# A change to a kernel

A Trainium2 kernel in raw Bass. Each change is traced through the code before it is run; then its result is given, and at the end why.

## The inputs

From the reference program:

~~~python
D_MODEL = 1024
BATCH = 1
SEQ = 512
DEPTH = 2
N_A = DEPTH // 2
N_B = DEPTH - N_A
N_HEADS = 16
HEAD_DIM = D_MODEL // N_HEADS
CONV_W = 3
D_FF = 2816
Q_BLOCK = 128
EPS = 1e-6
DEPTH_2 = 1
GLA_HEADS = 4
GLA_DK = D_MODEL // 2 // GLA_HEADS
GLA_DV = D_MODEL // GLA_HEADS
GLA_QK_W = GLA_HEADS * GLA_DK
GLA_V_W = GLA_HEADS * GLA_DV
GLA_GATE_RANK = 16
GLA_GATE_NORMALIZER = 16.0
GLA_LOG_GATE_MIN = -0.5
GLA_CHUNK = 64
SWA_HEADS = 8
SWA_KV_HEADS = 2
SWA_HEAD_DIM = 128
SWA_Q_W = SWA_HEADS * SWA_HEAD_DIM
SWA_KV_W = SWA_KV_HEADS * SWA_HEAD_DIM
SWA_WINDOW = 128
SWA_BLOCK = 128
ROPE_THETA = 10000.0
D_FF_2 = -(-8 * D_MODEL // (3 * 256)) * 256
NORM_EPS = 1e-6
IN_SPLITS = (GLA_QK_W, GLA_QK_W, GLA_V_W, GLA_V_W, GLA_GATE_RANK, GLA_GATE_RANK,
             SWA_Q_W, SWA_KV_W, SWA_KV_W, D_MODEL, D_MODEL)
D_IN = sum(IN_SPLITS)
_drawn_inputs = setup_inputs
def setup_inputs(seed=0):
    out = dict(first_inputs(seed))
    for name, value in second_inputs(seed + 1).items():
        if name != "x":
            out[name + "_2"] = value
    return out
def setup_inputs(seed=0):
    import zlib
    import numpy as np
    out = dict(_drawn_inputs(seed))
    spreads = {}
    factors = {'attn_norm': 2.751,
     'ffn_norm': 4.208,
     'kv_norm': 8.0,
     'k_norm': 8.0,
     'q_norm': 8.0,
     'norm_mix_g_2': 4.615,
     'gla_gate_bias_fwd_2': 8.0,
     'gla_gate_up_bwd_2': 2.685,
     'gla_gate_bias_bwd_2': 64.0,
     'gla_out_norm_g_2': 27.096,
     'swa_q_norm_g_2': 23.423,
     'swa_k_norm_g_2': 23.124,
     'swa_sinks_2': 8.0,
     'norm_ffn_g_2': 16.435}
    for name, (base, spread) in spreads.items():
        noise = np.random.default_rng([zlib.crc32(name.encode()), seed]).standard_normal(out[name].shape)
        drawn = base * np.exp(spread * noise) if base else spread * noise
        out[name] = __import__('jax').numpy.asarray(drawn.astype(out[name].dtype))
    for name, factor in factors.items():
        out[name] = (out[name] * factor).astype(out[name].dtype)
    return out
~~~

## The kernel

This version passes the check below. Parts that the changes do not touch are left out, as marked.

~~~python
from contextlib import ExitStack
import numpy as np
import concourse.bass as bass
from concourse import mybir
F32 = mybir.dt.float32
F32R = mybir.dt.float32r
BF16 = mybir.dt.bfloat16
ACT = mybir.ActivationFunctionType
ALU = mybir.AluOpType
AX = mybir.AxisListType
P = 128
S = 512
D = 1024
KT = D // P
TB = S // P
FF = 2816
FT = FF // P
EPS = 1e-6
NEG = -1e30
HEADS = 16
HD = D // HEADS
PAIRS = HEADS // 2
# ... lines 23 to 42 left out
    def __init__(self, stream, ring, iters, units, first=0):
        self.first = first
# ... lines 45 to 54 left out
    def unit(self, i, j):
        return i * self.U + (self.base + j)
    def slot(self, j):
        return (j + self.first) % self.ring
# ... lines 59 to 67 left out
        self.engine, self.sem = engine, sem
# ... lines 69 to 84 left out
    def link(self, ins):
        self.n += 1
        ins.then_inc(self.sem, 1)
        self.engine.wait_ge(self.sem, self.value())
def loop(engine, iters, body, steps=None, start=0):
# ... lines 90 to 103 left out
def build(nc, T, out):
    with ExitStack() as ctx:
        sems = {}
        def sem(name):
            if name not in sems:
                sems[name] = ctx.enter_context(nc.semaphore(name))
            return sems[name]
        LINE = 512
        pos = [(nc.sbuf_base + 31) // 32 * 32]
        def at(name, shape, dt, offset=None):
            size = int(np.prod(shape[1:])) * (2 if dt == BF16 else 4)
            if offset is None:
                offset = pos[0]
                pos[0] += (size + 31) // 32 * 32
            return nc.alloc_sbuf_tensor_at(name, shape, dt, offset=offset)
        IDF = at("IDF", [P, P], F32)
        ONE = at("ONE", [P, P], F32)
        TINY = at("TINY", [P, 80], F32)
        MASKW = at("MASKW", [P, 3 * P], BF16)
        MUPPER, MCAUSAL = MASKW[:, 0:P], MASKW[:, 2 * P:3 * P]
        PRM = at("PRM", [P, N_PRM], F32)
# ... lines 125 to 135 left out
        XH = at("XH", [P, KT, S], F32R)
        XL = at("XL", [P, KT, S], F32R)
# ... lines 138 to 142 left out
        RING = at("RING", [P, 4, 2, KT, P], F32R)
        WH, WL = [RING[:, s, 0] for s in range(4)], [RING[:, s, 1] for s in range(4)]
        W_at = [None] * 10
        W = [None] * 10
# ... lines 147 to 149 left out
        BIG = pos[0]
        KB = 1024
# ... lines 152 to 156 left out
        XIN = at("XIN", [P, TB, D], F32, BIG)
        PROW = at("PROW", [P, 3, P], F32, BIG + 16 * KB)
        CST = at("CST", [P, C_GF], F32, BIG + 18 * KB)
# ... lines 160 to 163 left out
        XSS, XR, XRR = [TINY[:, c:c + TB] for c in (48, 52, 56)]
# ... lines 165 to 168 left out
        X2H = at("X2H", [P, KT, S], F32R, BIG)
        X2L = at("X2L", [P, KT, S], F32R, BIG + 16 * KB)
# ... lines 171 to 177 stand in the diff
        PROB = [[at(f"PROB{h}{q}", [P, (q + 1) * P], F32, BIG + (72 + 5 * h) * KB + (0, 512, 1536, 3072)[q])
                 for q in range(TB)] for h in range(2)]
        PT = [[at(f"PT{h}{j}", [P, (TB - j) * P], F32, (W_at[3 + 3 * h], W_at[4 + 3 * h], W_at[5] + 1024 * h,
                                                        W_at[4 + 3 * h] + 1536)[j]) if j != 2 else None for j in range(TB)] for h in range(2)]
        PT2 = at("PT2", [P, S], F32, W_at[5])
# ... lines 183 to 198 stand in the diff
            return ((3 + h, 0), (5 + h, 0), (7, h * 2 * P), (5 + h, 3 * P))[j]
        YGH = at("YGH", [P, KT, S], F32R, BIG)
        YGL = at("YGL", [P, KT, S], F32R, BIG + 16 * KB)
# ... lines 202 to 207 left out
        VG = [at(f"VG{k}", [P, TB, 2 * P], F32, BIG + (68, 52)[k] * KB) for k in range(2)]
        QS = [at(f"QS{k}", [P, S], F32, BIG + (72, 56)[k] * KB) for k in range(2)]
        KS = [at(f"KS{k}", [P, S], F32, BIG + (74, 58)[k] * KB) for k in range(2)]
        ON = at("ON", [P, TB, 2 * P], F32, BIG + 60 * KB)
        SD = [at(f"SD{d}", [P, NCH - 1, 2 * P], F32, BIG + (76 + 3 * d) * KB) for d in range(2)]
        SC = at("SC", [P, S], F32, BIG + 83 * KB)
        KTF = at("KTF", [P, S], F32, BIG + 85 * KB)
        QD = [at(f"QD{d}", [P, S], F32, W_at[3 + d]) for d in range(2)]
        KI = [at(f"KI{d}", [P, S], F32, W_at[5 + d]) for d in range(2)]
        KTT = [at(f"KTT{d}", [P, S], F32, W_at[7 + d]) for d in range(2)]
# ... lines 218 to 256 left out
        PS = ctx.enter_context(nc.psum_tensor("PS", [P, 8, S], F32))
# ... lines 258 to 261 left out
        def wphase(ring, iters, units, first=0):
            return WeightPhase(stream, ring, iters, units, first)
# ... lines 264 to 268 left out
        kvf, qg, b_out = rows(T["w_kvf"]), rows(T["b_w_qg"][0]), rows(T["b_w_out"][0])
# ... lines 270 to 272 left out
        def ffn_phases(l):
# ... lines 274 to 279 left out
            return wphase(4, FT // 2, u), wphase(3, KT // 2, d)
        ph = {}
        ph["mix"] = wphase(3, KT, [(a_in, 0, KT, col(D)), (a_in, 0, KT, col(2 * D)), (a_in, 0, KT, col(0))])
        ph["mix_out"] = wphase(4, 2, square_units(a_out))
        ph["up0"], ph["down0"] = ffn_phases(0)
# ... lines 285 to 292 stand in the diff
        def columns(w, *starts):
            return [(w, 0, KT, lambda i, c=c: c) for c in starts]
        ph["gla"] = wphase(4, 1, [u for i in range(GH) for u in columns(
            w_in, G_Q + i * P, G_K + i * P, G_V + 2 * i * P, G_V + (2 * i + 1) * P, G_R + 2 * i * P, G_R + (2 * i + 1) * P)])
        ph["ga"] = wphase(4, 1, columns(w_in, *[GA + m * P for m in range(5)]))
        SWA_DOUBLES = (S_K, S_Q, S_Q + 2 * P, S_V, S_Q + 4 * P, S_Q + 6 * P)
        ph["swa"] = wphase(4, 1, columns(w_in, *[c + u * P for c in SWA_DOUBLES for u in range(2)]), first=2)
# ... lines 300 to 307 left out
        high_done, split_done, unit_done = sem("weights_high"), sem("weights_split"), sem("unit_done")
# ... lines 309 to 315 left out
        ORDER = {0: 0, 1: 1, 2: 2, 3: 3, 4: 4, 5: 5}
# ... lines 317 to 397 left out
        def _(pe):
            def unit(p, i, j, bank, xh, xl, first=True, last=True, ready=None):
                pe.wait_ge(split_done, p.unit(i, j) + 1)
                s, (_, k0, nk, _) = p.slot(j), p.units[j]
                for k in range(nk):
                    if ready:
                        pe.wait_ge(ready[0], ready[2] + ready[1] * (k0 + k + 1))
                    o = PS[:, bank, :]
                    pe.matmul(o, WH[s][:, k, :], xh[:, k0 + k, :], start=first and k == 0, stop=False)
                    pe.matmul(o, WH[s][:, k, :], xl[:, k0 + k, :], start=False, stop=False)
                    mm = pe.matmul(o, WL[s][:, k, :], xh[:, k0 + k, :], start=False, stop=last and k == nk - 1)
                mm.then_inc(unit_done, 1)
# ... lines 410 to 472 left out
                         [(sem("ffn_a"), (l + 1) * FT), (sem("ffn_g"), (l + 1) * FT)])
# ... lines 474 to 480 stand in the diff
                kf, qf = KQF[0][p % 2], KQF[1][p % 2]
                def product_of(h, q):
                    n, r = (q + 1) * P, slice(HD * h, HD * h + HD)
# ... lines 484 to 486 left out
                product_of(0, 3).then_inc(sem("scores_a3"), 1)
                product_of(1, 3).then_inc(sem("scores_b3"), 1)
                product_of(0, 1).then_inc(sem("scores_a1"), 1)
                product_of(1, 2)
                product_of(0, 2)
                pe.wait_ge(sem("scores_a1"), p + 1)
                product_of(1, 1)
                product_of(0, 0).then_inc(sem("scores_rest"), 1)
                product_of(1, 0).then_inc(sem("scores_rest"), 1)
            def turn(p):
                for h in range(2):
                    pe.wait_ge(sem("prob"), (2 * p + h + 1) * TB)
                    for j in (0, 1, 3, 2):
                        bank, c = prob_place(h, j)
                        for q in range(j, TB):
                            tr = pe.transpose(PS[:, bank, c + (q - j) * P:c + (q - j + 1) * P],
                                              PROB[h][q][:, j * P:(j + 1) * P], IDF[:, :])
# ... lines 504 to 511 stand in the diff
                pe.wait_ge(sem("pt_a"), 3 * (p + 1))
                pe.wait_ge(sem("pt_b"), 3 * (p + 1))
                pe.wait_ge(sem("pt_2"), p + 1)
                for j in range(TB):
                    for h in range(2):
# ... lines 517 to 556 stand in the diff
                    mm.then_inc(sem("half_done"), 1)
            def gate_half(n, half):
                p, bank = ph["late"], n % 2
                s = p.slot(n)
# ... lines 561 to 567 stand in the diff
                    o = PS[:, bank, :]
                    pe.matmul(o, WH[s][:, k, :], XH[:, k, :], start=k == 0, stop=False)
                    pe.matmul(o, WH[s][:, k, :], XL[:, k, :], start=False, stop=False)
                    mm = pe.matmul(o, WL[s][:, k, :], XH[:, k, :], start=False, stop=k == KT - 1)
                if half:
                    mm.then_inc(unit_done, 1)
            def narrow_products(n, ready):
                pe.wait_ge(sem("narrow"), ready)
                for k in range(KT):
                    pe.wait_ge(sem("resid"), tiles(n) + k + 1)
                    r = k % 4 * NC
                    mm = pe.matmul(PS[r:r + NC, 4, :], NAR[:, k, :], XT[:, k, :], start=k < 4, stop=k >= 4,
                                   skip_group_check=True)
                    if k >= 4:
                        mm.then_inc(sem("narrow_sum"), 1)
# ... lines 583 to 585 left out
            def attention():
                p = ph["gate"]
                narrow_products(1, 1)
                unit(p, 0, 0, 0, XH, XL, ready=(sem("xld"), 1, scaled(1)))
                row_sums(1)
                unit(p, 0, 1, 1, XH, XL)
                unit(p, 0, 2, 2, XH, XL)
                fold(W[1][:, 0:S], 2)
                pe.wait_ge(sem("narrow"), 2)
                for t in range(TB):
                    tr = pe.transpose(PS[:, 5, t * P:(t + 1) * P], W[0][:, t * P:(t + 1) * P], IDF[:, :])
# ... lines 597 to 648 stand in the diff
            def half_unit(p, j, half, bank, xh, xl, free=None, ready=None):
                s, o = p.slot(j), PS[:, bank, :]
                if half == 0:
                    pe.wait_ge(split_done, p.unit(0, j) + 1)
                    if free:
                        pe.wait_ge(*free)
                for k in range(4 * half, 4 * half + 4):
# ... lines 656 to 659 left out
                    mm = pe.matmul(o, WL[s][:, k, :], xh[:, k, :], start=False, stop=k == KT - 1)
                if half:
                    mm.then_inc(unit_done, 1)
            def token_block(p, j, t, half_sem, free, bank=0):
                s = p.slot(j)
                if t == 0:
                    pe.wait_ge(split_done, p.unit(0, j + 1) + 1)
# ... lines 667 to 670 left out
                for k in range(KT):
                    pe.matmul(o, XH[:, k, c], RING[:, s:s + 2, 0, k, :], start=k == 0, stop=False)
                    pe.matmul(o, XH[:, k, c], RING[:, s:s + 2, 1, k, :], start=False, stop=False)
                    mm = pe.matmul(o, XL[:, k, c], RING[:, s:s + 2, 0, k, :], start=False, stop=k == KT - 1)
# ... lines 675 to 694 left out
                        pe.wait_ge(sem("token_scale"), 2)
# ... lines 696 to 1003 left out
        def _(act):
            steps = Steps(act, sem("act_step"))
            link = steps.link
            def rsqrt(v, r, rr, ready, value, done):
                act.wait_ge(ready, value)
                link(act.activation(r, v, ACT.Ln))
                link(act.activation(r, r, ACT.Exp, scale=-0.5))
                act.activation(rr, r, ACT.Square).then_inc(done, 1)
            def norm(n):
                rsqrt(W[4][:, 0:S], W[5][:, 0:S], W[6][:, 0:S], sem("nv"), ORDER[n] + 2, sem("nrr"))
            def residual(n, iters, tpi, gains):
                def body(i):
                    for t in range(tpi):
# ... lines 1017 to 1023 left out
                        act.activation(W[2 + t % 2][:, 0:S], tile(XT, m), ACT.Square).then_inc(sem("sq"), 1)
                        for xh, _, row in gains:
                            act.activation(tile(xh, m), tile(XT, m), ACT.Copy,
                                           scale=column(PRM, m + row)).then_inc(sem("xhd"), 1)
                if gains:
                    loop(act, iters, body, steps)
            def ffn(l, n, conv, gains):
                norm(n)
                def body(i):
                    for q in range(2):
# ... lines 1034 to 1037 left out
                        act.wait_ge(sem("ffn_h"), m + l * FT + 1)
                        act.wait_ge(sem("prm_ready"), 4)
# ... lines 1040 to 1079 stand in the diff
                    act.wait_ge(sem("score_max"), p * NS + k + 1)
                    pr, c = PROB[h][q][:, :], 4 * h + q
                    act.activation(pr, pr, ACT.Exp, bias=NEGM[:, c:c + 1], scale=-1.0,
                                   accum_out=RS[:, c:c + 1]).then_inc(sem("exp"), 1)
            def scale_probs(p, h):
                act.wait_ge(sem("sums_inverted"), 2 * p + h + 1)
                for head, q in SOFT:
                    if head == h:
                        c = 4 * h + q
                        act.activation(PROB[h][q][:, :], PROB[h][q][:, :], ACT.Copy,
                                       scale=RINV[:, c:c + 1]).then_inc(sem("prob"), 1)
            def turned_probs(p):
                if p > 0:
                    act.wait_ge(sem("weighed"), p * 2 * TB)
                for j, done in ((0, 1), (1, 3), (3, 3)):
                    act.wait_ge(sem("prob_t"), 2 * p * TB + done)
                    bank, c = prob_place(0, j)
                    act.copy(PT[0][j][:, :], PS[:, bank, c:c + (TB - j) * P]).then_inc(sem("pt_a"), 1)
                act.wait_ge(sem("prob_t"), 2 * (p + 1) * TB)
                act.copy(PT2[:, :], PS[:, 7, :]).then_inc(sem("pt_2"), 1)
            def load_cums(p):
                for h in range(2):
                    if p > 0:
                        act.wait_ge(sem("score_max"), (p - 1) * NS + NS - 1 + h)
                    act.dma_start(CUM[h], cums[2 * p + h, :].partition_broadcast(P)).then_inc(sem("cums_loaded"), 16)
            def high_out(m):
# ... lines 1106 to 1108 left out
                    act.wait_ge(sem("o_read"), m + 1)
                if m == 0:
                    act.wait_ge(unit_done, ph["quads"].unit(0, 23) + 1)
                act.copy(OH[:, m, :], OF[:, m, :]).then_inc(sem("o_high"), 1)
            def sigmoid(n):
                to = [OF[:, m, :] for m in (0, 1, 2, 3, 6, 7)] + [t[:, :] for t in SGT]
                act.wait_ge(sem("g_evicted"), n + 1)
                act.activation(to[n], to[n], ACT.Sigmoid).then_inc(sem("gate"), 1)
            def attention():
                act.wait_ge(sem("resid"), tiles(1) + KT)
                for m in range(KT):
                    act.activation(X2H[:, m, :], XT[:, m, :], ACT.Copy,
                                   scale=PRM[:, R_KV + m:R_KV + m + 1]).then_inc(sem("x2_high"), 1)
                norm(1)
                sigmoid(0)
                sigmoid(1)
                act.wait_ge(sem("fg_z"), 1)
                link(act.activation(W[2][:, 0:S], W[1][:, 0:S], ACT.Abs))
                link(act.activation(W[2][:, 0:S], W[2][:, 0:S], ACT.Exp, scale=-1.0))
                act.activation(W[2][:, 0:S], W[2][:, 0:S], ACT.Ln, bias=ONEC).then_inc(sem("fg_sp"), 1)
                sigmoid(2)
                sigmoid(3)
# ... lines 1131 to 1186 stand in the diff
                            high_out(m)
            def gla_gates(first, last):
                for k in range(first, last):
# ... lines 1190 to 1193 left out
                    link(act.activation(sp, ZC[k][:, :], ACT.Abs))
# ... lines 1195 to 1382 left out
            rsqrt(XSS, XR, XRR, sem("nv"), 1, sem("nrr"))
# ... lines 1384 to 1405 left out
        def _(dve):
            steps = Steps(dve, sem("dve_step"))
            link = steps.link
            def newton(v, r, rr, ready, value, out_, signal=None):
                dve.wait_ge(ready, value)
                link(dve.scalar_tensor_tensor(v, v, -0.5, rr, ALU.mult, ALU.mult))
                ins = dve.scalar_tensor_tensor(out_, v, 1.5, r, ALU.add, ALU.mult)
                if signal is None:
                    link(ins)
                else:
                    ins.then_inc(signal, 1)
            def norm(n, between=None):
                dve.wait_ge(sem("nsum"), ORDER[n] + 2)
                dve.tensor_scalar(W[4][:, 0:S], PS[:, 7, :], 1.0 / D, EPS, ALU.mult, ALU.add).then_inc(sem("nv"), 1)
                if between:
                    between()
                newton(W[4][:, 0:S], W[5][:, 0:S], W[6][:, 0:S], sem("nrr"), ORDER[n] + 2, W[0][:, 0:S])
# ... lines 1423 to 1488 left out
            def scores_max(p, first, last):
# ... lines 1490 to 1494 left out
                for k in range(first, last):
# ... lines 1496 to 1498 left out
                        dve.wait_ge(sem(("scores_a3", "scores_b3")[k]), p + 1)
                    else:
                        dve.wait_ge(sem("scores_rest"), 2 * (p + 1))
                    dve.wait_ge(sem("cum_masked"), NS * p + k + 1)
                    bank, at_ = score_place(h, q)
                    dve.tensor_tensor_reduce(PROB[h][q][:, :], PS[:, bank, at_:at_ + n], CUM[h][:, 0:n], -1.0, 3.0e38,
                                             ALU.add, ALU.min, NEGM[:, c:c + 1]).then_inc(sem("score_max"), 1)
# ... lines 1506 to 1508 left out
            def invert_sums(p, h):
                dve.wait_ge(sem("exp"), p * NS + NS - 1 + h)
                dve.reciprocal(RINV[:, 4 * h:4 * h + 4], RS[:, 4 * h:4 * h + 4]).then_inc(sem("sums_inverted"), 1)
            def turned_probs(p):
                if p > 0:
                    dve.wait_ge(sem("weighed"), p * 2 * TB)
                for j, done in ((0, 1), (1, 3), (3, 3)):
# ... lines 1516 to 1538 stand in the diff
                    ins = dve.tensor_copy(OF[:, p, :], PS[:, 2, :])
                else:
                    dve.wait_ge(sem("gate"), p + 1 if p < 4 else p - 1)
                    ins = dve.tensor_tensor(OF[:, p, :], PS[:, 2, :], OF[:, p, :], ALU.mult)
                ins.then_inc(sem("o_read"), 1)
            def take_gate(n):
                to = [OF[:, m, :] for m in (0, 1, 2, 3, 6, 7)] + [t[:, :] for t in SGT]
                if n < 4:
                    dve.wait_ge(unit_done, ph["gate"].unit(0, n) + 1)
                else:
                    dve.wait_ge(unit_done, ph["late"].unit(0, n - 4) + 1)
                dve.tensor_tensor(to[n], PS[:, n if n < 4 else n % 2, :], W[0][:, 0:S], ALU.mult).then_inc(sem("g_evicted"), 1)
            def late_gate(m):
                dve.wait_ge(sem("gate"), 3 + m)
                dve.wait_ge(sem("o_read"), m + 1)
                dve.tensor_tensor(OF[:, m, :], OF[:, m, :], SGT[m - 4][:, :], ALU.mult).then_inc(sem("o_gated"), 1)
            def low_out(m):
                dve.wait_ge(sem("o_high"), m + 1)
                dve.tensor_tensor(OL[:, m, :], OF[:, m, :], OH[:, m, :].bitcast(F32), ALU.subtract).then_inc(sem("o_low"), 1)
            def attention():
                def second_low(first, last):
                    for m in range(first, last):
                        dve.wait_ge(sem("x2_high"), m + 1)
# ... lines 1562 to 1622 stand in the diff
                        late_gate(5)
# ... lines 1624 to 1632 left out
            def cumulate(k):
# ... lines 1634 to 1638 left out
                dve.tensor_tensor_scan(o, RESET[:, :], lg, 0.0, ALU.mult, ALU.add).then_inc(sem("g_cum"), 1)
# ... lines 1640 to 1722 left out
                dve.scalar_tensor_tensor(EPS_R3, EPS_R3, EPS, EPS_R3, ALU.mult, ALU.mult).then_inc(sem("token_scale"), 1)
# ... lines 1724 to 1959 left out
            dve.tensor_scalar(XSS, XSS, 1.0 / D, EPS, ALU.mult, ALU.add).then_inc(sem("nv"), 1)
# ... lines 1961 to 2054 left out
    half = P // 2
# ... lines 2056 to 2073 left out
~~~

## The check

Each version is built for the chip and then run in the instruction-level simulator with its race detector on. The run must end, and the outputs must be finite and agree with the reference within bounds. A version can fail by a data race, a semaphore race, a deadlock, NaN or inf, wrong values, a read of memory that it has not written, or a refusal by the build. The simulator fills memory that was never written with NaN and refuses most reads of bytes that still belong to an earlier tile.

## Change 1, to the kernel above

~~~diff
--- before.py
+++ after.py
@@ -171,7 +171,12 @@
         OH = at("OH", [P, KT, S], F32R, BIG)
         OL = at("OL", [P, KT, S], F32R, BIG + 16 * KB)
         OF = at("OF", [P, KT, S], F32, BIG + 32 * KB)
-        KQN = [at(n, [P, TB, 2 * P], F32, BIG + (48 + 4 * k) * KB) for k, n in enumerate(("KN", "QN"))]
+        HSQ = at("HSQ", [P, S], F32, BIG + 48 * KB)
+        HSQH = at("HSQH", [P, S], F32R, BIG + 50 * KB)
+        HSQL = at("HSQL", [P, S], F32R, BIG + 52 * KB)
+        EPSF = at("EPSF", [P, S], F32, BIG + 54 * KB)
+        ONE64 = at("ONE64", [P, P], F32R, BIG + 84 * KB)
+        HRRF = at("HRRF", [P, S], F32, BIG + 86 * KB)
         KQF = [[at(f"{n}{b}", [P, S], F32, BIG + (56 + 4 * k + 2 * b) * KB) for b in range(2)]
                for k, n in enumerate(("KF", "QF"))]
         VF = [at(f"VF{b}", [P, TB, 2 * P], F32, BIG + (64 + 4 * b) * KB) for b in range(2)]
@@ -183,16 +188,13 @@
         for h in range(2):
             PT[h][2] = PT2[:, h * 2 * P:(h + 1) * 2 * P]
         SGT = [at(f"SGT{k}", [P, S], F32, BIG + (82 + 2 * k) * KB) for k in range(2)]
-        SQT = W[2][:, 0:S]
+        HVF, HRF = W[1][:, 0:S], W[2][:, 0:S]
         NAR = at("NAR", [P, KT, NC], F32, W_at[7])
         FOLD = at("FOLD", [P, P], F32, W_at[7] + KB)
         CUM = [W[8][:, 0:S], W[9][:, 0:S]]
         RT, EPS_R = TINY[:, 0:TB], TINY[:, TB:2 * TB]
-        VAR, HR, HRR = [TINY[:, 8 * (k + 1):8 * (k + 2)].rearrange("p (t h) -> p t h", t=2) for k in range(3)]
         SOFT = [(h, q) for q in (3, 2, 1, 0) for h in range(2)]
         NS = len(SOFT)
-        def chunk_index(n):
-            return 4 * (n // 6) + n % 6
         def score_place(h, q):
             return ((5 + h, 3 * P), (7, h * 2 * P), (5 + h, 0), (3 + h, 0))[q]
         def prob_place(h, j):
@@ -285,8 +287,16 @@
         G_FIRST = [0, 1, 2, 3]
         G_LAST = [6, 7, 4, 5]
         ph["gate"] = wphase(4, 1, [(qg, 0, KT, lambda i, m=m: D + m * P) for m in G_FIRST])
-        ph["quads"] = wphase(4, 1, [(w, 0, KT, lambda i, c=c + (2 * n + u) * P: c) for n in range(4)
-                                    for w, c in ((kvf, 0), (qg, 0), (kvf, D)) for u in range(2)])
+        HEAD_UNITS = [("k", 0), ("q", 0), ("v", 0), ("v", 1), ("k", 1)]
+        for p in range(PAIRS - 1):
+            if p % 2 == 0:
+                HEAD_UNITS += [("q", p + 1), ("k", p + 2), ("q", p + 2)] if p < PAIRS - 2 else [("q", p + 1)]
+            else:
+                HEAD_UNITS += [("v", p + 1), ("v", p + 2), ("k", p + 2)]
+        ph["quads"] = wphase(4, 1, [(qg if part == "q" else kvf, 0, KT, lambda i, c=(D if part == "v" else 0) + m * P: c)
+                                    for part, m in HEAD_UNITS])
+        def head_unit(part, m):
+            return HEAD_UNITS.index((part, m))
         ph["late"] = wphase(4, 1, [(qg, 0, KT, lambda i, m=m: D + m * P) for m in G_LAST])
         ph["attn_out"] = wphase(4, 2, square_units(b_out))
         ph["up1"], ph["down1"] = ffn_phases(1)
@@ -474,7 +484,9 @@
             def scores(p):
                 pe.wait_ge(sem("k_feature"), p + 1)
                 pe.wait_ge(sem("q_feature"), p + 1)
-                if p > 0:
+                if p == 0:
+                    pe.wait_ge(sem("v_ready"), 2)
+                else:
                     pe.wait_ge(sem("pt_a"), 3 * p)
                     pe.wait_ge(sem("pt_b"), 3 * p)
                     pe.wait_ge(sem("pt_2"), p)
@@ -504,8 +516,8 @@
                         tr.then_inc(sem("prob_t"), 1)
             def weigh(p):
                 pe.wait_ge(sem("v_ready"), 2 * (p // 2 + 1))
-                if p < PAIRS - 1:
-                    pe.wait_ge(sem("q_feature"), p + 2)
+                if p == 0:
+                    pe.wait_ge(sem("g_evicted"), 3)
                 else:
                     pe.wait_ge(sem("o_read"), p)
                 v = VF[p // 2 % 2]
@@ -517,40 +529,48 @@
                         c = (p % 2 * 2 + h) * HD
                         pe.matmul(PS[HD * h:HD * h + HD, 2, j * P:S], v[:, j, c:c + HD], PT[h][j][:, :], start=j == 0,
                                   stop=j == TB - 1, skip_group_check=True).then_inc(sem("weighed"), 1)
-            def feature_major(k, p):
-                quad, pair = divmod(p, 2)
-                pe.wait_ge(sem(("k_normed", "q_normed")[k]), 2 * (quad + 1))
-                if k == 0:
-                    if p >= 2:
-                        pe.wait_ge(sem("o_read"), p - 1)
+            def head_half(n, half):
+                p, bank = ph["quads"], n % 2
+                j = head_unit("kq"[bank], n // 2)
+                s = p.slot(j)
+                if half == 0:
+                    pe.wait_ge(split_done, p.unit(0, j) + 1)
+                    if n < 2:
+                        pe.wait_ge(sem("g_evicted"), n + 1)
+                    elif n < 4 or n % 4 < 2:
+                        pe.wait_ge(sem("var"), n - 1)
                     else:
-                        pe.wait_ge(sem("g_evicted"), 4)
-                else:
-                    pe.wait_ge(sem("k_feature"), p + 1)
-                for t in range(TB):
-                    tr = pe.transpose(PS[:, 2, t * P:(t + 1) * P], KQN[k][:, t, pair * P:(pair + 1) * P], IDF[:, :])
-                tr.then_inc(sem(("k_turned", "q_turned")[k]), 1)
-            def token_piece(quad, part, t):
+                        pe.wait_ge(sem("v_ready"), (n + 1) // 2)
+                xh, xl = (X2H, X2L) if bank == 0 else (XH, XL)
+                for k in range(4 * half, 4 * half + 4):
+                    o = PS[:, bank, :]
+                    pe.matmul(o, WH[s][:, k, :], xh[:, k, :], start=k == 0, stop=False)
+                    pe.matmul(o, WH[s][:, k, :], xl[:, k, :], start=False, stop=False)
+                    mm = pe.matmul(o, WL[s][:, k, :], xh[:, k, :], start=False, stop=k == KT - 1)
+                if half:
+                    mm.then_inc(unit_done, 1)
+            def head_sums(n):
+                pe.wait_ge(sem("sq_split"), 2 * n + 2)
+                pe.matmul(PS[:, n % 2, :], ONE64[:, :], HSQH[:, :], start=True, stop=False)
+                pe.matmul(PS[:, n % 2, :], ONE64[:, :], HSQL[:, :], start=False, stop=True).then_inc(sem("sq_sum"), 1)
+            def value_piece(quad, t):
                 p = ph["quads"]
-                j = quad * 6 + part * 2
+                j = head_unit("v", 2 * quad)
                 s = p.slot(j)
-                xh, xl = (XH, XL) if part == 1 else (X2H, X2L)
-                bank, half = t // 2, t % 2
+                bank, half = (3 if quad == 0 else 0) + t // 2, t % 2
                 if t == 0:
                     pe.wait_ge(split_done, p.unit(0, j + 1) + 1)
                 if half == 0:
-                    n = quad * 3 + part
-                    if n == 0:
-                        pe.wait_ge(sem("g_evicted"), 1 + bank)
-                    else:
-                        quad_, part_ = divmod(n - 1, 3)
-                        pe.wait_ge(sem(("k_normed", "q_normed", "v_ready")[part_]), 2 * quad_ + bank + 1)
+                    if quad > 0:
+                        pe.wait_ge(sem("var"), 4 * quad + 1 + bank)
+                    elif t == 0:
+                        pe.wait_ge(sem("g_evicted"), 4)
                 o = PS[:, bank, half * 2 * P:(half + 1) * 2 * P].rearrange("p (a n) -> p a n", a=2)
                 for k in range(KT):
                     c = slice(t * P, (t + 1) * P)
-                    pe.matmul(o, xh[:, k, c], RING[:, s:s + 2, 0, k, :], start=k == 0, stop=False)
-                    pe.matmul(o, xh[:, k, c], RING[:, s:s + 2, 1, k, :], start=False, stop=False)
-                    mm = pe.matmul(o, xl[:, k, c], RING[:, s:s + 2, 0, k, :], start=False, stop=k == KT - 1)
+                    pe.matmul(o, X2H[:, k, c], RING[:, s:s + 2, 0, k, :], start=k == 0, stop=False)
+                    pe.matmul(o, X2H[:, k, c], RING[:, s:s + 2, 1, k, :], start=False, stop=False)
+                    mm = pe.matmul(o, X2L[:, k, c], RING[:, s:s + 2, 0, k, :], start=False, stop=k == KT - 1)
                 if t == TB - 1:
                     mm.then_inc(unit_done, 2)
                 elif half:
@@ -561,7 +581,7 @@
                 if half == 0:
                     pe.wait_ge(split_done, p.unit(0, n) + 1)
                     if n < 2:
-                        pe.wait_ge(sem("v_ready"), 6 + n + 1)
+                        pe.wait_ge(sem("var"), 15 + n)
                     else:
                         pe.wait_ge(sem("g_evicted"), 4 + n - 1)
                 for k in range(4 * half, 4 * half + 4):
@@ -597,52 +617,56 @@
                 tr.then_inc(sem("scale_t"), 1)
                 unit(p, 0, 3, 3, XH, XL)
                 pe.wait_ge(sem("x2_low"), KT)
-                for part in range(2):
-                    for t in range(TB):
-                        token_piece(0, part, t)
-                for t in range(TB):
-                    token_piece(0, 2, t)
-                    if t % 2 == 0:
-                        feature_major(t // 2, 0)
+                for n in range(2):
+                    head_half(n, 0)
+                    head_half(n, 1)
+                head_sums(0)
+                value_piece(0, 0)
+                head_sums(1)
+                for t in range(1, TB):
+                    value_piece(0, t)
+                head_half(2, 0)
+                head_half(2, 1)
                 for p in range(PAIRS):
-                    quad = p // 2 + 1
+                    k_next, q_next = 2 * p + 2, 2 * p + 3
                     scores(p)
+                    if p % 2 == 1 and p < PAIRS - 1:
+                        head_sums(k_next)
                     if p > 0:
                         weigh(p - 1)
                     if p == PAIRS - 1:
+                        gate_half(1, 1)
                         gate_half(2, 0)
                         gate_half(2, 1)
+                        turn(p)
                         gate_half(3, 0)
+                        gate_half(3, 1)
+                    elif p % 2 == 0:
+                        head_sums(k_next)
+                        head_half(q_next, 0)
+                        head_half(q_next, 1)
+                        if p < PAIRS - 2:
+                            head_half(k_next + 2, 0)
+                            head_half(k_next + 2, 1)
+                            head_sums(q_next)
+                            turn(p)
+                            head_half(q_next + 2, 0)
+                            head_half(q_next + 2, 1)
+                        else:
+                            gate_half(0, 0)
+                            gate_half(0, 1)
+                            head_sums(q_next)
+                            turn(p)
+                            gate_half(1, 0)
+                    else:
+                        quad = p // 2 + 1
+                        value_piece(quad, 0)
+                        head_sums(q_next)
+                        for t in range(1, TB):
+                            value_piece(quad, t)
                         turn(p)
-                        gate_half(3, 1)
-                    elif quad == 4:
-                        gate_half(0, 0)
-                        feature_major(0, p + 1)
-                        gate_half(0, 1)
-                        feature_major(1, p + 1)
-                        gate_half(1, 0)
-                        turn(p)
-                        gate_half(1, 1)
-                    elif p % 2 == 0:
-                        token_piece(quad, 0, 0)
-                        feature_major(0, p + 1)
-                        token_piece(quad, 0, 1)
-                        feature_major(1, p + 1)
-                        token_piece(quad, 0, 2)
-                        turn(p)
-                        token_piece(quad, 0, 3)
-                        token_piece(quad, 1, 0)
-                        token_piece(quad, 1, 1)
-                    else:
-                        token_piece(quad, 1, 2)
-                        token_piece(quad, 1, 3)
-                        token_piece(quad, 2, 0)
-                        token_piece(quad, 2, 1)
-                        turn(p)
-                        feature_major(0, p + 1)
-                        token_piece(quad, 2, 2)
-                        feature_major(1, p + 1)
-                        token_piece(quad, 2, 3)
+                        head_half(k_next + 2, 0)
+                        head_half(k_next + 2, 1)
                 weigh(PAIRS - 1)
                 residual(ph["attn_out"], 2, 1, OH, OL, (sem("o_low"), 1, 0),
                          [(sem("g_evicted"), 7), (sem("g_evicted"), 8)])
@@ -1040,40 +1064,32 @@
                         act.copy(tile(HH, m), g[:, 0:S]).then_inc(sem("ffn_high"), 1)
                 loop(act, FT // 2, body, steps)
                 residual(n + 1, KT // 2, 2, gains)
-            def chunk_done(n):
-                part, c = divmod(n, 2)
+            def head_square(n):
+                part, pair = n % 2, n // 2
+                act.wait_ge(unit_done, ph["quads"].unit(0, head_unit("kq"[part], pair)) + 1)
+                act.wait_ge(sem("sq_split"), 2 * n)
+                act.activation(HSQ[:, :], PS[:, part, :], ACT.Square).then_inc(sem("squared"), 1)
+                if pair >= 2:
+                    act.wait_ge(sem("scores_rest"), 2 * (pair - 1))
+                act.copy(KQF[part][pair % 2][:, :], PS[:, part, :]).then_inc(sem("head_raw"), 1)
+                act.wait_ge(sem("squared"), n + 1)
+                if n > 0:
+                    act.wait_ge(sem("sq_sum"), n)
+                act.copy(HSQH[:, :], HSQ[:, :]).then_inc(sem("sq_split"), 1)
+            def head_rsqrt(n):
+                rsqrt(HVF, HRF, HRRF[:, :], sem("var"), n + 1, sem("var_rr"))
+            def values(quad, c):
                 if c:
-                    act.wait_ge(unit_done, ph["quads"].unit(0, 2 * part + 1) + 1)
+                    act.wait_ge(unit_done, ph["quads"].unit(0, head_unit("v", 2 * quad + 1)) + 1)
                 else:
-                    act.wait_ge(sem("half_done"), part + 1)
-            def chunk_square(n):
-                k = chunk_index(n)
-                chunk_done(n)
-                if k > 0:
-                    act.wait_ge(sem("sums_read"), k)
-                act.activation(SQT, PS[:, n % 2, :], ACT.Square).then_inc(sem("squared"), 1)
-            def chunk_rsqrt(n):
-                k = chunk_index(n)
-                rsqrt(VAR, HR, HRR, sem("var"), k + 1, sem("var_rr"))
-            def chunk_values(n):
-                quad, c = n // 6, n % 2
-                chunk_done(n)
+                    act.wait_ge(sem("half_done"), quad + 1)
                 if quad >= 2:
                     act.wait_ge(sem("weighed"), (2 * quad - 2) * 2 * TB)
                 for t in range(2):
-                    cp = act.activation(VF[quad % 2][:, 2 * c + t, :], PS[:, c, t * 2 * P:(t + 1) * 2 * P], ACT.Copy,
+                    cp = act.activation(VF[quad % 2][:, 2 * c + t, :], PS[:, (3 if quad == 0 else 0) + c,
+                                                                         t * 2 * P:(t + 1) * 2 * P], ACT.Copy,
                                         scale=RT[:, 2 * c + t:2 * c + t + 1])
                 cp.then_inc(sem("v_ready"), 1)
-            def feature_copy(k, p):
-                act.wait_ge(sem(("k_turned", "q_turned")[k]), p + 1)
-                if p >= 2:
-                    act.wait_ge(sem("scores_rest"), 2 * (p - 1))
-                to = KQF[k][p % 2][:, :]
-                if k == 0:
-                    cp = act.copy(to, PS[:, 2, :])
-                else:
-                    cp = act.activation(to, PS[:, 2, :], ACT.Copy, scale=PRM[:, R_QN:R_QN + 1])
-                cp.then_inc(sem(("k_feature", "q_feature")[k]), 1)
             def exps(p, first, last):
                 for k in range(first, last):
                     h, q = SOFT[k]
@@ -1131,56 +1147,49 @@
                 act.preload_act_table_set("natural_log_exp_and_others")
                 act.wait_ge(sem("fg_c"), 1)
                 act.dma_start(cums[:, :], W[4][P - HEADS:P, 0:S]).then_inc(sem("cums_stored"), 16)
-                for n in range(4):
-                    chunk_square(n)
-                    chunk_rsqrt(n)
-                    if n == 0:
-                        act.wait_ge(sem("cums_stored"), 16)
-                        load_cums(0)
-                feature_copy(0, 0)
-                chunk_values(4)
-                feature_copy(1, 0)
-                chunk_values(5)
+                head_square(0)
+                act.wait_ge(sem("cums_stored"), 16)
+                load_cums(0)
+                head_square(1)
+                head_rsqrt(0)
+                head_rsqrt(1)
+                values(0, 0)
+                values(0, 1)
                 for p in range(PAIRS):
-                    n = 6 * (p // 2 + 1)
-                    exps(p, 0, 5)
-                    if p % 2 == 1 and p < 6:
-                        chunk_rsqrt(n + 2)
-                    exps(p, 5, NS)
+                    k_next, q_next = 2 * p + 2, 2 * p + 3
+                    if p < PAIRS - 1:
+                        head_square(k_next if p % 2 == 0 else q_next)
+                    if p == PAIRS - 1:
+                        exps(p, 0, NS)
+                    else:
+                        first = 5 if p % 2 == 0 else 2
+                        exps(p, 0, first)
+                        head_rsqrt(k_next)
+                        exps(p, first, NS)
                     if p % 2 == 0:
-                        feature_copy(0, p + 1)
+                        head_square(q_next)
                     scale_probs(p, 0)
                     scale_probs(p, 1)
                     if p < PAIRS - 1:
                         load_cums(p + 1)
                     if p % 2 == 0:
-                        if p < 6:
-                            chunk_square(n)
-                        feature_copy(1, p + 1)
-                        if p < 6:
-                            chunk_rsqrt(n)
+                        head_rsqrt(q_next)
+                        turned_probs(p)
+                        if p < PAIRS - 2:
+                            head_square(k_next + 2)
                         else:
                             sigmoid(4)
-                        turned_probs(p)
-                        if p < 6:
-                            chunk_square(n + 1)
-                            chunk_rsqrt(n + 1)
-                            chunk_square(n + 2)
-                        else:
                             for m in range(4):
                                 high_out(m)
-                            sigmoid(5)
-                    elif p < 6:
-                        chunk_square(n + 3)
-                        chunk_rsqrt(n + 3)
+                    elif p < PAIRS - 1:
+                        values(p // 2 + 1, 0)
+                        head_rsqrt(q_next)
                         turned_probs(p)
-                        chunk_values(n + 4)
-                        feature_copy(0, p + 1)
-                        feature_copy(1, p + 1)
-                        chunk_values(n + 5)
+                        values(p // 2 + 1, 1)
                     else:
+                        sigmoid(5)
+                        turned_probs(p)
                         sigmoid(6)
-                        turned_probs(p)
                         high_out(4)
                         sigmoid(7)
                         for m in range(5, 8):
@@ -1516,23 +1525,21 @@
                     dve.wait_ge(sem("prob_t"), (2 * p + 1) * TB + done)
                     bank, c = prob_place(1, j)
                     dve.tensor_copy(PT[1][j][:, :], PS[:, bank, c:c + (TB - j) * P]).then_inc(sem("pt_b"), 1)
-            def chunk_sums(n):
-                k = chunk_index(n)
-                eps = EPS_R[:, 2 * (n % 2):2 * (n % 2) + 2].unsqueeze(2).to_broadcast([P, 2, 4])
-                dve.wait_ge(sem("squared"), k + 1)
-                dve.tensor_reduce(VAR, SQT.rearrange("p (t h c) -> p t h c", t=2, h=4), AX.X, ALU.add).then_inc(sem("sums_read"), 1)
-                dve.wait_ge(sem("sums_read"), k + 1)
-                dve.scalar_tensor_tensor(VAR, VAR, 1.0 / HD, eps, ALU.mult, ALU.add).then_inc(sem("var"), 1)
-            def chunk_norm(n):
-                quad, part, c = n // 6, n % 6 // 2, n % 2
-                k = 4 * quad + 2 * part + c
-                newton(VAR, HR, HRR, sem("var_rr"), k + 1, HR)
-                if quad > 0:
-                    dve.wait_ge(sem(("k_turned", "q_turned")[part]), 2 * quad)
-                dve.tensor_tensor(KQN[part][:, 2 * c:2 * c + 2, :].rearrange("p t (h c) -> p t h c", h=4),
-                                  PS[:, c, :].rearrange("p (t h c) -> p t h c", t=2, h=4),
-                                  HR.unsqueeze(3).to_broadcast([P, 2, 4, HD]),
-                                  ALU.mult).then_inc(sem(("k_normed", "q_normed")[part]), 1)
+            def head_low(n):
+                dve.wait_ge(sem("sq_split"), 2 * n + 1)
+                dve.tensor_tensor(HSQL[:, :], HSQ[:, :], HSQH[:, :].bitcast(F32), ALU.subtract).then_inc(sem("sq_split"), 1)
+            def head_mean(n):
+                dve.wait_ge(sem("sq_sum"), n + 1)
+                dve.scalar_tensor_tensor(HVF, PS[:, n % 2, :], 1.0 / HD, EPSF[:, :], ALU.mult, ALU.add).then_inc(sem("var"), 1)
+            def head_norm(n):
+                part, pair = n % 2, n // 2
+                newton(HVF, HRF, HRRF[:, :], sem("var_rr"), n + 1, HRF)
+                f = KQF[part][pair % 2][:, :]
+                dve.wait_ge(sem("head_raw"), n + 1)
+                if part == 0:
+                    dve.tensor_tensor(f, f, HRF, ALU.mult).then_inc(sem("k_feature"), 1)
+                else:
+                    dve.scalar_tensor_tensor(f, f, PRM[:, R_QN:R_QN + 1], HRF, ALU.mult, ALU.mult).then_inc(sem("q_feature"), 1)
             def take_out(p):
                 dve.wait_ge(sem("weighed"), (p + 1) * 2 * TB)
                 if p in (4, 5):
@@ -1562,61 +1569,76 @@
                         dve.scalar_tensor_tensor(X2L[:, m, :], XT[:, m, :], PRM[:, R_KV + m:R_KV + m + 1],
                                                  X2H[:, m, :].bitcast(F32), ALU.mult, ALU.subtract).then_inc(sem("x2_low"), 1)
                 second_low(0, 2)
-                norm(1, lambda: second_low(2, 4))
+                def beside_norm():
+                    dve.wait_ge(sem("nv"), ORDER[1] + 2)
+                    dve.tensor_scalar(EPSF[:, :], W[4][:, 0:S], EPS, None, ALU.mult)
+                    second_low(2, 4)
+                norm(1, beside_norm)
                 dve.wait_ge(sem("narrow_sum"), 4)
                 dve.tensor_tensor(W[1][:, 0:S], PS[:, 4, :], W[0][:, 0:S], ALU.mult).then_inc(sem("narrow"), 1)
                 second_low(4, KT)
+                link(dve.memset(ONE64[:, :].bitcast(F32), 0.0))
+                for r in (slice(0, HD), slice(HD, P)):
+                    dve.memset(ONE64[r, r].bitcast(F32), 1.0)
                 take_gate(0)
                 take_gate(1)
                 dve.wait_ge(sem("narrow_sum"), 5)
                 dve.tensor_scalar(W[1][:, 0:S], PS[:, 6, :], PRM[:, R_BF:R_BF + 1], None, ALU.add).then_inc(sem("fg_z"), 1)
                 link(dve.memset(W[5][:, 0:S], 1.0))
                 dve.wait_ge(sem("scale_t"), 1)
-                link(dve.tensor_copy(RT, PS[:, 5, 0:S:P]))
-                link(dve.reciprocal(EPS_R, RT))
-                dve.scalar_tensor_tensor(EPS_R, EPS_R, EPS, EPS_R, ALU.mult, ALU.mult).then_inc(sem("token_scale"), 1)
+                dve.tensor_copy(RT, PS[:, 5, 0:S:P]).then_inc(sem("token_scale"), 1)
                 dve.wait_ge(sem("fg_sp"), 1)
                 link(dve.scalar_tensor_tensor(W[3][:, 0:S], W[1][:, 0:S], 0.0, W[2][:, 0:S], ALU.min, ALU.subtract))
                 dve.tensor_tensor_scan(W[4][:, 0:S], W[5][:, 0:S], W[3][:, 0:S], 0.0, ALU.mult, ALU.subtract).then_inc(sem("fg_c"), 1)
                 take_gate(2)
                 take_gate(3)
-                dve.wait_ge(sem("token_scale"), 1)
-                for n in range(4):
-                    chunk_sums(n)
-                    chunk_norm(n)
+                head_low(0)
+                head_mean(0)
+                head_low(1)
+                head_norm(0)
+                head_mean(1)
+                head_norm(1)
                 for p in range(PAIRS):
-                    n = 6 * (p // 2 + 1)
-                    if p % 2 == 1 and p < 6:
-                        chunk_sums(n + 2)
-                    scores_max(p, 0, 5)
-                    if p % 2 == 1 and p < 6:
-                        chunk_norm(n + 2)
-                    scores_max(p, 5, NS)
+                    k_next, q_next = 2 * p + 2, 2 * p + 3
+                    if p == PAIRS - 1:
+                        scores_max(p, 0, NS)
+                    elif p % 2 == 0:
+                        scores_max(p, 0, 2)
+                        head_low(k_next)
+                        scores_max(p, 2, 5)
+                        head_mean(k_next)
+                        scores_max(p, 5, NS)
+                    else:
+                        scores_max(p, 0, 2)
+                        head_mean(k_next)
+                        head_low(q_next)
+                        scores_max(p, 2, 5)
+                        head_norm(k_next)
+                        scores_max(p, 5, NS)
+                        head_mean(q_next)
                     if p > 0:
                         take_out(p - 1)
                     invert_sums(p, 0)
                     invert_sums(p, 1)
                     if p % 2 == 0:
-                        if p < 6:
-                            chunk_sums(n)
-                            chunk_norm(n)
+                        head_norm(k_next)
+                        head_low(q_next)
+                        head_mean(q_next)
+                        turned_probs(p)
+                        head_norm(q_next)
+                        if p < PAIRS - 2:
+                            head_low(k_next + 2)
                         else:
                             take_gate(4)
-                        turned_probs(p)
-                        if p < 6:
-                            chunk_sums(n + 1)
-                            chunk_norm(n + 1)
-                        else:
                             for m in range(4):
                                 low_out(m)
-                            take_gate(5)
-                    elif p < 6:
-                        chunk_sums(n + 3)
-                        chunk_norm(n + 3)
+                    elif p < PAIRS - 1:
+                        head_norm(q_next)
                         turned_probs(p)
                     else:
+                        take_gate(5)
+                        turned_probs(p)
                         take_gate(6)
-                        turned_probs(p)
                         late_gate(4)
                         low_out(4)
                         take_gate(7)
~~~

### Trace

1. Diff inventory.
- SBUF: KQN leaves. New are HSQ, HSQH, HSQL, EPSF (BIG+48, 50, 52, 54 KB), ONE64 (BIG+84 KB, 512 B) and HRRF (BIG+86 KB, 2 KB). HVF and HRF are W[1] and W[2].
- Weights: "quads" follows HEAD_UNITS.
- PE: scores and weigh waits change. feature_major and token_piece give way to head_half and head_sums (banks 0/1) and value_piece (banks 3/4, then 0/1). The gate_half wait changes and the loop is reordered.
- ACT: head_square, head_rsqrt and values are new. feature_copy goes.
- DVE: head_low, head_mean and head_norm are new, with EPSF and the ONE64 memsets. The EPS_R computation goes.

2. Does HEAD_UNITS match PE consumption? The list is k0 q0 v0 v1 k1 | q1 k2 q2 | v2 v3 k3 | q3 k4 q4 | v4 v5 k5 | q5 k6 q6 | v6 v7 k7 | q7, 24 units. PE runs n=0, 1, values 0, n=2. At p=0 it runs n=3, 4, 5, at p=1 values 1 and n=6, at p=2 n=7, 8, 9, at p=5 values 3 and n=14, and at p=6 n=15. The orders are identical. `RING[:, s:s + 2, ...]` needs adjacent slots: v starts at j=2, 8, 14, 20, so slots 2, 0, 2, 0. No pair wraps, and `unit_done` gains 2 per pair.

3. Do new buffers collide? HSQ through EPSF fill 48..56 KB, KQF 56..64, VF 64..72, PROB 72..82. ONE64 lies under SGT[1] (84..86). SGT[1] is first written by `take_gate(7)`, which waits for late unit 3. PE issues that in p=7, after `head_sums(15)` in p=6, and the Trainium skill's TensorE page says matmuls complete in program order. HRRF at 86..88 KB overlaps nothing printed in this phase; the limit of the region is in left-out lines, and visible buffers already reach 87 KB. Earlier data there is released by DVE's waits on `nsum` and `narrow_sum`, which PE raises in attention.

4. Is each new operand written first? ONE64 is zeroed with a link, then both 64-blocks are set to one. PE reads it after `sq_split` 2, a DVE increment behind both memsets. EPSF is EPS·W[4], taken after `nv` 3 and before `newton` changes W[4]; W[4] then holds mean square plus eps, the inverse square of the token scale, so it equals the removed EPS/RT². Bank 7 fills all rows with token sums, since W[0] from it scales feature-major tiles. RT reaches ACT: `head_rsqrt(0)` waits for `var` 1, a DVE increment behind the RT copy.

5. Is `sq_split` a two-engine race? ACT raises it to 2n+1 only after waiting for 2n at head_square's top. DVE raises it to 2n+2 after waiting for 2n+1. The increments form a chain. HSQ is rewritten after 2n, when both readers are done. HSQH waits for `sq_sum` n, and HSQL follows through `sq_split`.

6. Does head_sums overwrite raw data too early? It waits for 2n+2, and the ACT increment in that chain comes after the Square and raw copy on a strict FIFO queue. It then writes bank n%2, which DVE reads once `sq_sum` is n+1.

7. Bank reuse in head_half: n=2 and 3 wait for `var` 1 and 2, the means of n=0 and 1. n=4 and 5 wait for 3 and 4. n=6 waits for `v_ready` 3 (values(1,0), bank 0) and n=7 for 4 (bank 1). n=8 and 9 wait for `var` 7 and 8. n=14 and 15 wait for `v_ready` 7 and 8. Values 1 wait for `var` 5 and 6, and values 3 for 13 and 14. gate_half 0 and 1 wait for `var` 15 and 16. Each names the last reader of that bank. For quad 0, bank 3 waits for `g_evicted` 4, and bank 4's narrow reader is earlier on DVE. scores(0) needs banks 3/4 and waits for `v_ready` 2. Bank 2 in weigh(0) waits for `g_evicted` 3.

8. HVF, HRF and HRRF: W[1] and W[2] last served the gate scan on DVE, before head_mean(0). ACT writes HRF only after `var` n+1. DVE order is norm(0) before mean(1), and p=1 gives mean(4), norm(4), mean(5), norm(5). So one value is live at a time, and newton's second step is linked before HRF is used.

9. KQF: pair b waits for `scores_rest` 2(pair-1). Pair 2 waits for 2 (scores(0)) and pair 7 for 12 (scores(5)). DVE normalises in place after `head_raw` n+1, then signals the feature. q keeps its PRM gain, k has none, as before.

10. Deadlock, first trip. PE scores(0), head_sums(2) needs square(2) on ACT and low(2) after two maxima: both are available. head_half(3), head_half(4) needs `var` 3: mean(2) runs after five maxima. head_sums(3) needs square(3), after the exps, and low(3) after norm(2): ACT rsqrt(2) precedes both. turn(0) needs scaled probabilities, which wait on inversion only. head_half(5) has `var` 4, and square(4) has `sq_sum` 4 from PE before turn.

11. Middle trip p=1. scores(1) has both features at 2. head_sums(4) uses low(4) from the end of p=0. ACT square(5) waits for `sq_sum` 5, already issued. PE value(1,0) needs `var` 5, then head_sums(5) runs; DVE mean(5) follows scores_max, releasing piece 2's `var` 6. ACT values(1,0) needs `half_done` 2, raised by piece 1 before that wait. rsqrt(5) and norm(5) follow. VF for quad 2 at p=3 needs `weighed` 16, met by weigh(1) in p=2.

12. Last trips. At p=6 gate 0 uses `var` 15, and PE finishes it before head_sums(15), so take_gate(4) and sigmoid(4) proceed. OH's wait for unit 23 is q7, already done. At p=7 gate_half(1,1) and gate 2 (`g_evicted` 5) come before turn. gate 3 needs `g_evicted` 6 from take_gate(5), which only needs late unit 1. take_out(6) needs `gate` 5, met by sigmoid(4). The open gate-1 group sits alone in bank 1 across scores (banks 3–7) and weigh (bank 2).

13. Legality: head_mean has one PSUM input. PE writes only PSUM. The memsets start at partitions 0 and 64. HSQH and HSQL are written as F32R. ONE64 is written through an F32 bitcast; 0 and 1 need no rounding. The Trainium skill does not say whether a builder check looks at that.

14. Weighing: no fault found on the printed lines. The riskiest access is head_sums overwriting the raw projection in its own bank, closed by `pe.wait_ge(sem("sq_split"), 2 * n + 2)`. What remains is the bitcast memset and left-out users of removed names. A pass is expected.

Verdict before the run: it passes the check (chance of passing: 84 in 100).

### Result

The version passed the check. It also gave the right result on a Trainium2 chip.

## Why change 1 passed

A near version failed with a data race:

~~~text
PsumBankConflict: PSUM bank conflict (core 0): PE WRITE(PS) and the earlier Activation READ(PS) both use PSUM bank 3, partitions 0-31, and nothing orders them: the earlier instruction is Activation instruction #149 and engine PE is only synchronized with Activation instructions through #147.
Prior Instruction I-10652 : ACT Activation out=[dt.float32@VF0_101_set+256:[[1024, 128], [1, 256]]] in=[dt.float32@PS_set+1792:[[4096, 128], [1, 256]], 0, dt.float32@TINY_51_set+1:[[80, 128], [1, 1]], 0] func=ActivationFunctionType.Copy  update:S[v_ready]++1
[cut]
~~~

From that version to this one:

~~~diff
--- before.py
+++ after.py
@@ -485,5 +485,7 @@
                 pe.wait_ge(sem("k_feature"), p + 1)
                 pe.wait_ge(sem("q_feature"), p + 1)
-                if p > 0:
+                if p == 0:
+                    pe.wait_ge(sem("v_ready"), 2)
+                else:
                     pe.wait_ge(sem("pt_a"), 3 * p)
                     pe.wait_ge(sem("pt_b"), 3 * p)
@@ -502,6 +504,4 @@
                 pe.wait_ge(sem("scores_a1"), p + 1)
                 product_of(1, 1)
-                if p == 0:
-                    pe.wait_ge(sem("v_ready"), 2)
                 product_of(0, 0).then_inc(sem("scores_rest"), 1)
                 product_of(1, 0).then_inc(sem("scores_rest"), 1)
@@ -538,8 +538,8 @@
                     if n < 2:
                         pe.wait_ge(sem("g_evicted"), n + 1)
-                    elif n % 4 == 0 or n < 4:
+                    elif n < 4 or n % 4 < 2:
                         pe.wait_ge(sem("var"), n - 1)
                     else:
-                        pe.wait_ge(sem("v_ready"), n // 4 * 2 + (1 if n % 4 == 2 else 2))
+                        pe.wait_ge(sem("v_ready"), (n + 1) // 2)
                 xh, xl = (X2H, X2L) if bank == 0 else (XH, XL)
                 for k in range(4 * half, 4 * half + 4):
~~~

The most fragile place is bank 3 in the first trip. `value_piece` now puts quad 0 in banks 3 and 4, and ACT's `values(0, c)` reads them there. `score_place` returns `(3 + h, 0)` for q=3, so the first products of `scores(0)`, `product_of(0, 3)` and `product_of(1, 3)`, write the same two banks. `pe.wait_ge(sem("v_ready"), 2)` at the head of `scores` for p == 0 holds PE until all four copies (two in each `values` call) are done.

In the near version that wait stood just before `product_of(0, 0)`, which goes to bank 5. The message names an ACT copy reading `PS_set+1792`: 1792 = 3·512 + 256, the second half of bank 3. It writes `VF0` at +256 and raises `v_ready`, so it is `values(0, 0)` at t=1. PE was ordered only through ACT #147, not #149. The PE instruction is not printed; it is likely `product_of(0, 3)`, the first bank 3 write after the value pieces.

The deciding rule is in the PSUM page and the message alike: two engines may not use one bank and quadrant unordered. Later quads use banks 0 and 1, so only p == 0 needs this wait. The old kernel kept quad 0's values in banks 0 and 1, away from the scores. The second difference, in `head_half`, does not touch bank 3. It mends a separate fault by reading: the near formula makes n=5 wait for `v_ready` 4 in p=0, while ACT raises 3 and 4 only after the value pieces that PE issues in p=1, so PE would not get past that wait. The printed message does not report this. The near version on a chip: not run.

The trace in hindsight. The forecast was right. Step 7 decided it: it lists "scores(0) needs banks 3/4 and waits for `v_ready` 2", the very line the near version had too late. The same step gives n=5 the wait `var` 4, where the near version had `v_ready` 4. Recounted: `values(0, 0)` and `values(0, 1)` raise `v_ready` to 2, and the q=3 products land in banks 3 and 4. Step 14 called a different access the riskiest, `head_sums` over its own raw bank; its closing wait also holds. Step 3's region limit and step 14's users of removed names rested on left-out lines, and step 13 left open a builder check on the bitcast memset. The passing build and run settle these for the checker, and the correct chip result supports them there.

To carry over. When a change moves a product to other PSUM banks, list the next writer of each new bank by its place function, and check that the wait for the evicting copies stands before the first such write rather than a later one in the same routine.
